# A change to a kernel

A Trainium2 kernel in Tile. Each change is traced through the code before it is run; then its result is given, and at the end why.

## The inputs

From the reference program:

~~~python
D_MODEL = 1024
BATCH = 1
SEQ = 512
DEPTH = 1
CHUNK = 64
SSD_EXPAND = 2
SSD_INNER = SSD_EXPAND * D_MODEL
SSD_HEADDIM = 64
SSD_HEADS = SSD_INNER // SSD_HEADDIM
SSD_GROUPS = 4
SSD_STATE = 128
SSD_CONV = 4
SSD_XBC = SSD_INNER + 2 * SSD_GROUPS * SSD_STATE
SSD_CHUNK = CHUNK
ATT_HEADS = 16
ATT_HEADDIM = 64
ATT_LATENT = 256
IDX_HEADS = 8
IDX_HEADDIM = 64
TOPK_MAX = 256
Q_BLOCK = 128
REL_BUCKETS = 32
REL_MAX_DIST = 128
D_FF = 2816
FFN_CONV = 3
DN_ALPHA = (2.0 * DEPTH) ** 0.25
DN_BETA = (8.0 * DEPTH) ** -0.25
LN_EPS = 1e-5
kernel_name = "hybrid_ssd_dsa_gated_deepnorm_block"
~~~

The reference program's inputs, by name, type and shape:

~~~text
x: float32 [1, 512, 1024]
ln_in_g: float32 [1024]
ln_in_b: float32 [1024]
w_in: float32 [1, 1024, 9064]
ssd_conv_w: float32 [1, 4, 3072]
ssd_conv_b: float32 [1, 3072]
ssd_dt_bias: float32 [1, 32]
ssd_A_log: float32 [1, 32]
ssd_D: float32 [1, 32]
ssd_norm_g: float32 [1, 2048]
att_kv_norm_g: float32 [1, 256]
att_w_uk: float32 [1, 16, 256, 64]
att_w_uv: float32 [1, 16, 256, 64]
idx_k_norm_g: float32 [1, 64]
idx_k_norm_b: float32 [1, 64]
rel_bias: float32 [32, 16]
w_br_ssd: float32 [1, 2048, 1024]
w_br_att: float32 [1, 1024, 1024]
w_out: float32 [1, 1024, 1024]
ln1_g: float32 [1, 1024]
ln1_b: float32 [1, 1024]
ffn_w_up: float32 [1, 1024, 5632]
ffn_conv_w: float32 [1, 3, 5632]
ffn_conv_b: float32 [1, 5632]
ffn_w_down: float32 [1, 2816, 1024]
ln2_g: float32 [1, 1024]
ln2_b: float32 [1, 1024]
~~~

## The kernel

This version passes the check below.

~~~python
import itertools
import math
import numpy as np
import concourse.bass as bass
from concourse import mybir
from concourse._compat import with_exitstack
F32 = mybir.dt.float32
F32R = mybir.dt.float32r
AF = mybir.ActivationFunctionType
OP = mybir.AluOpType
PSUM = bass.MemoryType.PSUM
DRAM = bass.MemoryType.DRAM
P = 128
T = 512
NT = T // P
D = 1024
KD = D // P
NG = 4
NH = 32
FF = 2816
KF = FF // P
AH = 16
NP = AH // 2
EPS = 1e-5
ALPHA = 2.0 ** 0.25
BIG = 1e30
TOPK = 128
UW = 384
ATT_GATES = 2
SSD_GATES = 2
PINS = ((2, 2), (3, 1), (3, 3))
IN_STEPS = (1, 1, 2, 2)
OUT_STEPS = (0, 0, 0, 2, 4)
UNITS_A = [n / 18 for n in (0, 1, 1, 4, 2)]
UNITS_B = [n / 18 for n in (1, 2, 2, 5)]
PAD = 72
NOSYNC = mybir.DependencyInfo(mybir.DependencyClass.NoSync, mybir.DependencyReason.DATA)
VECS = [("ln_in_g", KD), ("ln_in_b", KD), ("kv_g", 2), ("conv_w", 96), ("conv_b", 24), ("norm_g", 16),
        ("ln1_g", KD), ("ln1_b", KD), ("ffn_w", 132), ("ffn_b", 44)]
ROWS = [("dt_bias", NH), ("A_log", NH), ("idx_g", 64), ("idx_b", 64), ("D", NH)]
def _offsets(parts):
    o, out = 0, {}
    for name, n in parts:
        out[name] = slice(o, o + n)
        o += n
    return out, o
def bcast(ap, n, parts=P):
    return bass.AP(tensor=ap.tensor, offset=ap.offset, ap=[[0, parts], [1, n]])
def tok(i):
    return slice(i * P, (i + 1) * P)
def half_of2(h):
    return slice(h * D, (h + 1) * D)
def half_of(h):
    return slice(h * T, (h + 1) * T)
@with_exitstack
def block_kernel(ctx, tc, A, out):
    nc = tc.nc
    E = ctx.enter_context
    cst = E(tc.tile_pool(name="cst", bufs=1))
    sml = E(tc.tile_pool(name="sml", bufs=2))
    wrw = E(tc.tile_pool(name="wrw", bufs=4))
    whl = E(tc.tile_pool(name="whl", bufs=3))
    dram = E(tc.tile_pool(name="dram", bufs=1, space=DRAM))
    ps_ = E(tc.tile_pool(name="ps", bufs=1, space=PSUM))
    pad = E(tc.tile_pool(name="pad", bufs=1, side="right"))
    pad.tile([P, PAD], F32, name="pad")
    wk = E(tc.tile_pool(name="wk", bufs=1, side="right"))
    BUFS = {"k4": 2, "g4": 2, "xs": 8, "v": 6, "y8": 2, "m2": 11, "xd": 4, "cv": 3, "e2": 2, "tn": 4, "to": 2, "kl": 2}
    def wt(tag, shape, name, dtype=F32):
        return wk.tile(shape, dtype, name=name, tag=tag, bufs=BUFS[tag])
    spread = ["m2", "m2", "xd", "m2", "cv", "m2", "m2", "xd", "m2", "cv", "m2", "xd", "m2", "cv", "m2", "xd"]
    spr = [0]
    def w16(name):
        spr[0] += 1
        return wt(spread[spr[0] % 16], [P, T], name, F32R)
    def ct(shape, name, dtype=F32):
        return cst.tile(shape, dtype, name=name, tag=name)
    def st(shape, name):
        return sml.tile(shape, F32, name=name, tag=name)
    def ps(tag, bufs=1):
        return ps_.tile([P, T], F32, name="p" + tag, tag=tag, bufs=bufs)
    def acc_tile():
        return ps("acc", 3)
    def tr_tile():
        return ps("tr", 2)
    rot = [0]
    def any_tile(tags):
        rot[0] += 1
        return ps(tags[rot[0] % len(tags)])
    def v3(t, n=NT, m=P):
        return t[:, :n * m].rearrange("p (a b) -> p a b", a=n)
    def flat(t):
        return t.rearrange("p a b -> p (a b)")
    xt = []
    for i in range(NT):
        t = wt("k4" if i < 2 else "g4", [P, D], "x")
        nc.sync.dma_start(t, A["x"][tok(i)])
        xt.append(t)
    raws = [wrw.tile([P, D], F32, name="wraw", tag="wraw") for _ in range(4)]
    nc.sync.dma_start(raws[0][:, :KD * 104], A["w_small"])
    voff, vn = _offsets(VECS)
    pvec = ct([P, vn], "pvec")
    nc.sync.dma_start(pvec, A["pvec"])
    vec = {n: pvec[:, s] for n, s in voff.items()}
    for j in range(3):
        nc.sync.dma_start(raws[1 + j], A["w_qi"][j])
    roff, rn = _offsets(ROWS)
    prow = wt("m2", [P, rn], "prow")
    nc.sync.dma_start(prow, bcast(A["prow"], rn))
    row = {n: prow[:, s] for n, s in roff.items()}
    Dv = ct([P, NH // 2], "Dv")
    ones = ct([P, P], "ones")
    nc.gpsimd.memset(ones, 1.0)
    ident = ct([P, P], "ident")
    nc.gpsimd.affine_select(ident, ones, pattern=[[1, P]], base=0, channel_multiplier=-1,
                            compare_op=OP.is_equal, fill=0.0)
    mhalf = ct([P, NT], "mhalf")
    nc.gpsimd.memset(mhalf, -0.5)
    upper = ct([P, P], "upper")
    nc.gpsimd.affine_select(upper, ones, pattern=[[1, P]], base=0, channel_multiplier=-1,
                            compare_op=OP.is_ge, fill=0.0)
    lastrow = ct([P, P], "lastrow")
    nc.gpsimd.affine_select(lastrow, ones, pattern=[[0, P]], base=-(P - 1), channel_multiplier=1,
                            compare_op=OP.is_equal, fill=0.0)
    e_t = ct([P, NH], "e_t")
    nc.gpsimd.memset(e_t, math.e)
    last_pow, last_w = [None], [None]
    def rsqrt_small(src, scale, eps, n, i=0):
        v = st([P, n], f"rs_v{n}_{i}")
        nc.vector.tensor_scalar(v, src, scale, eps, OP.mult, OP.add)
        y = st([P, n], f"rs_y{n}_{i}")
        last_pow[0] = nc.gpsimd.tensor_tensor(y, v, mhalf[:, :n], OP.pow)
        return y
    def split(hi, lo, src):
        nc.scalar.activation(hi, src, AF.Copy)
        return nc.vector.tensor_tensor(lo, src, hi.bitcast(F32), OP.subtract)
    def wload(src, ahead=400, dst=None):
        cols = src.shape[1]
        with tc.high_priority(offset=ahead):
            raw = wrw.tile([P, D], F32, name="wraw", tag="wraw")
            last_w[0] = nc.sync.dma_start(raw[:, :cols], src)
            if dst is None:
                hi = whl.tile([P, D], F32R, name="whi", tag="whi")
                lo = whl.tile([P, D], F32R, name="wlo", tag="wlo")
            else:
                hi, lo = dst
            nc.scalar.activation(hi[:, :cols], raw[:, :cols], AF.Copy)
            nc.vector.tensor_tensor(lo[:, :cols], raw[:, :cols], hi[:, :cols].bitcast(F32),
                                    OP.subtract)
        return hi, lo
    def w_halves(name, s):
        with tc.high_priority(offset=400):
            raw = wrw.tile([P, D], F32, name="wraw", tag="wraw")
            last_w[0] = nc.sync.dma_start(raw, A[name][s])
            w = [[w16("wh") for _ in range(2)] for _ in range(2)]
            for h in range(2):
                split(w[0][h], w[1][h], raw[:, half_of(h)])
        return w
    def w_(name, s, **kw):
        return wload(A[name][s], **kw)
    last_pe, chain = [None], [False]
    def pe(ins):
        if chain[0] and last_pe[0] is not None:
            tc.add_manual_dep(ins, last_pe[0].name, NOSYNC, reason="order")
        last_pe[0] = ins
    def mm(p, a, b, start, stop):
        pe(nc.tensor.matmul(p, a, b, start=start, stop=stop).ins)
    def mm_t(p, a, b):
        pe(nc.tensor.transpose(p, a, b).ins)
    def mm3(p, w, ws, r, first, last):
        mm(p, w[0][:, ws], r[0], start=first, stop=False)
        mm(p, w[1][:, ws], r[0], start=False, stop=False)
        mm(p, w[0][:, ws], r[1], start=False, stop=last)
    def proj(p, w, rhs, off=0, m=P, part=None):
        n = len(rhs)
        for k in range(*(part or (0, n))):
            mm3(p, w, slice(off + k * m, off + (k + 1) * m), rhs[k], k == 0, k == n - 1)
    def proj_h(w, p=None):
        p = p or acc_tile()
        proj(p, w, hT)
        return p
    def tok_mm(p, x, w, i, h, first, last):
        for j, (a, b) in enumerate(((0, 0), (1, 0), (0, 1))):
            nc.tensor.matmul(p, x[a][:, tok(i)], w[b][h], start=first and j == 0, stop=last and j == 2)
    def halves(w):
        return [[t[:, half_of(h)] for h in range(2)] for t in w]
    def ln_stats(src, i=0):
        s = st([P, 2, 6], "ln_st")
        for j in range(2):
            nc.vector.bn_stats(s[:, j], src[:, half_of(j)])
        mv = st([P, 2], f"ln_mv{i % 4}")
        nc.vector.bn_aggr(mv, s)
        return mv, rsqrt_small(mv[:, 1:2], 1.0, EPS, 1, i)
    def rms_bcast(sqs, n):
        s4 = ps("a")
        for i in range(NT):
            for j, sq in enumerate(sqs):
                nc.tensor.matmul(s4[:, i:i + 1], sq[:, tok(i)], ones[:, 0:1],
                                 start=j == 0, stop=j == len(sqs) - 1)
        r = rsqrt_small(s4[:, :NT], 1.0 / n, EPS, NT)
        dg = wt("m2", [P, NT, P], "dg")
        nc.vector.tensor_tensor(dg, ident[:, None, :].to_broadcast([P, NT, P]),
                                r[:, :, None].to_broadcast([P, NT, P]), OP.mult)
        rb = ps("b")
        nc.tensor.matmul(rb, ones, flat(dg), start=True, stop=True)
        return rb
    def stack_parts(even, odd, p, scale, cols):
        for dst, b in ((even, 0), (odd, 64)):
            src = p[b:b + 64, cols]
            nc.scalar.activation(dst[b:b + 64], src, AF.Copy, scale=scale)
            nc.vector.scalar_tensor_tensor(dst[64 - b:P - b], src, scale, dst[b:b + 64].bitcast(F32),
                                           OP.mult, OP.subtract)
    htok_d = dram.tile([P, NT, D], F32, name="htok_d")
    ac_d = dram.tile([NH, T], F32, name="ac_d")
    ea_d = dram.tile([NH, T], F32, name="ea_d")
    rb_d = dram.tile([AH, UW], F32, name="rb_d")
    rs_d = dram.tile([AH, P, UW], F32, name="rs_d")
    ga_d = dram.tile([KD, P, T], F32, name="ga_d")
    ms_c = tc.tile_pool(name="mssd", bufs=1)
    mssd = ms_c.__enter__().tile([P, KD, T], F32, name="mssd")
    kp_c = tc.tile_pool(name="keep", bufs=1)
    kp = kp_c.__enter__()
    hhi = kp.tile([P, KD, T], F32R, name="hhi")
    hlo = kp.tile([P, KD, T], F32R, name="hlo")
    hT = [(hhi[:, k], hlo[:, k]) for k in range(KD)]
    maskt = [kp.tile([P, P * (i + 1)], F32, name=f"mask{i}", tag=f"mask{i}") for i in range(NT)]
    ckhi = kp.tile([P, 2, T], F32R, name="ckhi")
    cklo = kp.tile([P, 2, T], F32R, name="cklo")
    ckn = [(ckhi[:, k], cklo[:, k]) for k in range(2)]
    SH = [P, NT, NH]
    dt, dts, acT, cd = [kp.tile(SH, F32, name=n, tag=n) for n in ("dt", "dts", "acT", "cd")]
    m8 = kp.tile([P, 8], F32, name="m8")
    nc.scalar.activation(st([P, 1], "warm"), ones[:, :1], AF.Copy)
    line = {}
    def put(eng, i):
        if eng in line:
            tc.add_manual_dep(i.ins, line[eng].name, NOSYNC, reason="order")
        line[eng] = i.ins
        return i
    V, S, G = "vector", "scalar", "gpsimd"
    rss, mvs, nms = [], [], []
    for i, t in enumerate(xt):
        s = st([P, 2, 6], f"x_st{i}")
        for j in range(2):
            put(V, nc.vector.bn_stats(s[:, j], t[:, half_of(j)]))
        mv = st([P, 2], f"x_mv{i}")
        put(V, nc.vector.bn_aggr(mv, s))
        v, y, nm = st([P, 1], f"x_v{i}"), st([P, 1], f"x_y{i}"), st([P, 1], f"x_nm{i}")
        put(V, nc.vector.tensor_scalar(v, mv[:, 1:2], 1.0, EPS, OP.mult, OP.add))
        last_pow[0] = put(G, nc.gpsimd.tensor_tensor(y, v, mhalf[:, :1], OP.pow))
        if i < 2:
            put(V, nc.vector.tensor_scalar(nm, mv[:, 0:1], -1.0, None, OP.mult))
        mvs.append(mv), rss.append(y), nms.append(nm)
    whls = [[whl.tile([P, D], F32R, name=n, tag=n) for n in ("whi", "wlo")] for _ in range(2)]
    y8s = [flat(wt("y8", [P, 4, T], "wq", F32R)) for _ in range(2)]
    wq = [whls[0]] + [[y[:, half_of2(j)] for y in y8s] for j in range(2)] + [whls[1]]
    wcols = [slice(0, KD * 104)] + [slice(0, D)] * 3
    def w_hi(j):
        put(S, nc.scalar.activation(wq[j][0][:, wcols[j]], raws[j][:, wcols[j]], AF.Copy))
    def w_lo(j):
        c = wcols[j]
        put(V, nc.vector.tensor_tensor(wq[j][1][:, c], raws[j][:, c], wq[j][0][:, c].bitcast(F32), OP.subtract))
    chain[0] = True
    trs = [acc_tile() for _ in range(3)] + [tr_tile() for _ in range(2)] + [ps(t) for t in "abc"]
    for i, n in ((1, 6), (2, 2)):
        for _ in range(n):
            mm(trs[7][:, :P], ident, xt[i][:, :P], start=True, stop=True)
    for i, t in enumerate(xt):
        if i < 2:
            put(S, nc.scalar.activation(t, t, AF.Identity, bias=nms[i]))
            put(S, nc.scalar.activation(t, t, AF.Copy, scale=rss[i]))
        for j in range(2):
            x_ = t[:, half_of(j)]
            if i > 1:
                put(V, nc.vector.tensor_scalar(x_, x_, mvs[i][:, 0:1], rss[i], OP.subtract, OP.mult))
            for k in range(4 * j, 4 * j + 4):
                mm_t(trs[k][:, tok(i)], t[:, tok(k)], ident)
        nc.sync.dma_start(htok_d[:, i], t)
    w_hi(0)
    hfs = [wt("v", [P, T], "hf") for _ in range(2)]
    def evict(k):
        if k > 1:
            hfs.append(wt("v", [P, T], "hf"))
        g_, b_ = vec["ln_in_g"][:, k:k + 1], vec["ln_in_b"][:, k:k + 1]
        if k in (1, 3, 5):
            put(S, nc.scalar.activation(hfs[k], trs[k], AF.Identity, bias=b_, scale=g_))
        else:
            put(V, nc.vector.tensor_scalar(hfs[k], trs[k], g_, b_, OP.mult, OP.add))
    for k in range(0, KD, 2):
        evict(k)
        evict(k + 1)
        for j in (k, k + 1):
            put(S, nc.scalar.activation(hhi[:, j], hfs[j], AF.Copy))
            put(V, nc.vector.tensor_tensor(hlo[:, j], hfs[j], hhi[:, j].bitcast(F32), OP.subtract))
        if k < 6:
            w_hi(1 + k // 2)
    for j in range(4):
        w_lo(j)
    accs = [acc_tile() for _ in range(3)]
    hTq = [(a[:, P:], b[:, P:]) for a, b in hT]
    TQ = T - P
    first = [(accs[0][:104], wq[0], 104, hT), (accs[1][:, :TQ], wq[1], P, hTq), (accs[2][:, :TQ], wq[2], P, hTq)]
    def his(j, ks):
        p, w, m, r = first[j]
        for k in ks:
            for x_ in r[k]:
                mm(p, w[0][:, k * m:(k + 1) * m], x_, start=k == 0 and x_ is r[k][0], stop=False)
    his(0, (0, 1))
    his(1, (0, 1))
    for k in range(2, KD, 2):
        his(0, (k, k + 1))
        his(1, (k, k + 1))
        his(2, (k - 2, k - 1))
    his(2, (6, 7))
    for p, w, m, r in first:
        for k in range(KD):
            mm(p, w[1][:, k * m:(k + 1) * m], r[k][0], start=False, stop=k == KD - 1)
    chain[0] = False
    for b in range(2):
        hs = slice(b * 64, (b + 1) * 64)
        nc.vector.tensor_copy(Dv[hs], row["D"][hs].rearrange("p (q b) -> p b q", b=2)[:, b])
    smallT = wt("m2", [104, T], "smallT")
    nc.scalar.activation(smallT, accs[0][:104], AF.Copy)
    qis = [wt("y8", [P, 4, T - P], "qi", F32R) for _ in range(2)]
    qi = [qis[h // 4][:, h % 4] for h in range(8)]
    for j in range(2):
        stack_parts(qi[2 * j], qi[2 * j + 1], accs[1 + j], 1.0, slice(0, TQ))
    for j in range(2, 4):
        p = any_tile("abc")
        proj(p[:, :TQ], wq[3] if j == 2 else w_("w_qi", j), hTq)
        stack_parts(qi[2 * j], qi[2 * j + 1], p, 1.0, slice(0, TQ))
    smt = wt("xs", [P, NT, 104], "smt")
    tr = v3(tr_tile(), NT, 104)
    for i in range(NT):
        nc.tensor.transpose(tr[:, i], smallT[:, tok(i)], ident[:104, :104])
    nc.vector.tensor_copy(smt, tr)
    sp1 = wt("m2", [P, T], "sp1")
    wi = sp1[:, 160:192].rearrange("p (a b) -> p a b", a=NT)
    nc.vector.tensor_scalar(wi, smt[:, :, 96:104], 8.0 ** -0.5 * 64.0 ** -0.5, None, OP.mult)
    ikey = [None, None]
    def index_keys():
        mv4 = sp1[:, 192:200].rearrange("p (a b) -> p a b", a=NT)
        for i in range(NT):
            s = st([P, 6], "kst")
            nc.vector.bn_stats(s, smt[:, i, :64])
            nc.vector.bn_aggr(mv4[:, i], s)
        rs4 = rsqrt_small(mv4[:, :, 1], 1.0, EPS, NT)
        kn = wt("xs", [P, NT, 2, 64], "kn")
        for i in range(NT):
            nc.vector.tensor_scalar(kn[:, i, 0], smt[:, i, :64], mv4[:, i, 0:1], rs4[:, i:i + 1],
                                    OP.subtract, OP.mult)
        K4 = [P, NT, 64]
        nc.vector.tensor_tensor(kn[:, :, 0], kn[:, :, 0], row["idx_g"][:, None, :].to_broadcast(K4), OP.mult)
        nc.vector.tensor_tensor(kn[:, :, 1], kn[:, :, 0], row["idx_b"][:, None, :].to_broadcast(K4), OP.add)
        nc.vector.tensor_copy(kn[:, :, 0], kn[:, :, 1])
        khi, klo = [wt("xs", [P, T], n, F32R) for n in ("khi", "klo")]
        ikey[:] = khi, klo
        tr = tr_tile()
        for i in range(NT):
            nc.tensor.transpose(tr[:, tok(i)], kn[:, i].rearrange("p a b -> p (a b)"), ident)
        split(khi, klo, tr)
    def scores():
        khi, klo = ikey
        nc.vector.memset(maskt[0], 0.0)
        nc.vector.memset(maskt[0][:64, 64:], BIG)
        for i in range(1, NT):
            K = P * (i + 1)
            S = maskt[i]
            for h in range(8):
                p = any_tile("abc")
                nc.tensor.matmul(p[:, :K], qi[h][:, tok(i - 1)], khi[:, :K], start=True, stop=False)
                nc.tensor.matmul(p[:, :K], qi[h][:, tok(i - 1)], klo[:, :K], start=False, stop=True)
                r = wt("v", [P, T], "rel")
                nc.scalar.activation(r[:, :K], p[:, :K], AF.Relu)
                if h == 0:
                    nc.vector.tensor_scalar(S, r[:, :K], wi[:, i, 0:1], None, OP.mult)
                else:
                    nc.vector.scalar_tensor_tensor(S, r[:, :K], wi[:, i, h:h + 1], S, OP.mult, OP.add)
            nc.vector.memset(S[:64, K - 64:], -3.0e38)
    def decays():
        dt4 = wt("m2", [P, 4, NT, NH], "dt4")
        u, e, s, s2 = [dt4[:, c] for c in range(4)]
        a = sp1[:, :NT * NH].rearrange("p (a b) -> p a b", a=NT)
        nc.vector.tensor_tensor(u, smt[:, :, 64:96], row["dt_bias"][:, None, :].to_broadcast(SH), OP.add)
        nc.vector.scalar_tensor_tensor(e, u, -1.0, u, OP.mult, OP.max)
        nc.scalar.activation(e, e, AF.Exp, scale=-1.0)
        nc.vector.tensor_scalar(s, e, 2.0, None, OP.add)
        nc.vector.reciprocal(s, s)
        nc.vector.tensor_tensor(s, s, e, OP.mult)
        nc.vector.tensor_tensor(s2, s, s, OP.mult)
        nc.vector.tensor_scalar(e, s2, 1.0 / 15.0, None, OP.mult)
        for c in (13, 11, 9, 7, 5, 3):
            nc.vector.scalar_tensor_tensor(e, e, 1.0 / c, s2, OP.add, OP.mult)
        nc.vector.scalar_tensor_tensor(e, e, 1.0, s, OP.add, OP.mult)
        nc.vector.tensor_scalar(u, u, 0.0, None, OP.max)
        nc.vector.scalar_tensor_tensor(dt, e, 2.0, u, OP.mult, OP.add)
        eA = sp1[:, 128:160]
        with tc.issue_after(last_pow[0].ins):
            nc.gpsimd.tensor_tensor(eA, e_t, row["A_log"], OP.pow)
        nc.vector.scalar_tensor_tensor(a, dt, -1.0, eA[:, None, :].to_broadcast(SH), OP.mult, OP.mult)
        ar = wt("m2", [NH, T], "ar")
        p = ps("c")
        for c in range(NT):
            nc.tensor.matmul(p[:NH, tok(c)], a[:, c], upper, start=True, stop=True)
        nc.scalar.activation(ar, p[:NH], AF.Copy)
        nc.sync.dma_start(ac_d, ar)
        ear = wt("m2", [NH, T], "ear")
        nc.scalar.activation(ear, ar, AF.Exp)
        nc.sync.dma_start(ea_d, ear)
        p = ps("c")
        for c in range(NT):
            nc.tensor.transpose(p[:, c * NH:(c + 1) * NH], ar[:, tok(c)], ident[:NH, :NH])
        nc.vector.tensor_copy(flat(acT), p[:, :NT * NH])
        p = ps("c")
        nc.tensor.matmul(p[:, :NT * NH], lastrow, flat(acT), start=True, stop=True)
        nc.scalar.activation(flat(cd), p[:, :NT * NH], AF.Exp)
        nc.vector.tensor_tensor(flat(u), p[:, :NT * NH], flat(acT), OP.subtract)
        nc.scalar.activation(u, u, AF.Exp)
        nc.vector.tensor_tensor(dts, dt, u, OP.mult)
    def latents():
        ck = [wt("xs", [P, T], "ck") for _ in range(2)]
        cks = [wt("m2", [P, T], "cks") for _ in range(2)]
        for j in range(2):
            p = proj_h(w_("w_ckv", j))
            nc.scalar.activation(ck[j], p, AF.Copy)
            nc.scalar.activation(cks[j], p, AF.Square)
        rb = rms_bcast(cks, 256)
        for j in range(2):
            nc.vector.scalar_tensor_tensor(ck[j], ck[j], vec["kv_g"][:, j:j + 1], rb, OP.mult, OP.mult)
            split(ckhi[:, j], cklo[:, j], ck[j])
    def select(i, after):
        S = maskt[i]
        for r in range(TOPK // 8):
            if r == 0:
                with tc.issue_after(after.ins):
                    nc.vector.max(out=m8, in_=S)
            else:
                nc.vector.max(out=m8, in_=S)
            nc.vector.match_replace(out=S, in_to_replace=m8, in_values=S, imm_value=-3.4e38)
        nc.vector.tensor_scalar(S, S, -3.2e38, BIG, OP.is_ge, OP.mult)
    cwb = ct([P, 120], "cwb")
    nc.vector.tensor_scalar(cwb, pvec[:, voff["conv_w"].start:voff["conv_b"].stop], 0.5, None, OP.mult)
    ngh = ct([P, 16], "ngh")
    nc.vector.tensor_scalar(ngh, vec["norm_g"], 0.5, None, OP.mult)
    def conv_silu(dst, p, c):
        y = wt("cv", [P, T], "cv")
        nc.scalar.activation(y, p, AF.Identity, bias=cwb[:, 96 + c:97 + c], scale=cwb[:, 72 + c:73 + c])
        for k in (2, 1, 0):
            d = 3 - k
            nc.vector.scalar_tensor_tensor(y[:, d:], p[:, :T - d], cwb[:, 24 * k + c:24 * k + c + 1],
                                           y[:, d:], OP.mult, OP.add)
        nc.scalar.activation(dst, y, AF.Tanh)
        nc.vector.scalar_tensor_tensor(dst, dst, 1.0, y, OP.add, OP.mult)
    def ssd_in(g):
        bc = wt("k4", [P, 2, T], "bc")
        BT, CT = bc[:, 0], bc[:, 1]
        st_ = {"CT": CT, "xs": []}
        sins[g] = st_
        conv_silu(BT, proj_h(w_("w_xbc", 16 + g)), 16 + g)
        yield
        conv_silu(CT, proj_h(w_("w_xbc", 20 + g)), 20 + g)
        tr = v3(tr_tile())
        for c in range(NT):
            nc.tensor.transpose(tr[:, c], BT[:, tok(c)], ident)
        bt = wt("m2", [P, NT, P], "bt")
        nc.scalar.activation(bt, tr, AF.Copy)
        tr = v3(tr_tile())
        for c in range(NT):
            nc.tensor.matmul(tr[:, c], BT[:, tok(c)], CT[:, tok(c)], start=True, stop=True)
        cbm = wt("m2", [P, NT, P], "cbm")
        nc.vector.tensor_tensor(cbm, tr, upper[:, None, :].to_broadcast([P, NT, P]), OP.mult)
        st_["bt"], st_["cbm"] = bt, cbm
        yield
        for j in range(4):
            p = proj_h(w_("w_xbc", 4 * g + j))
            xj = wt("xs", [P, T], "xs")
            conv_silu(xj, p, 4 * g + j)
            st_["xs"].append(xj)
            yield
    def ssd_core(g, j):
        s_ = sins[g]
        CT, bt, cbm, x_ = s_["CT"], s_["bt"], s_["cbm"], s_["xs"][j]
        q = 4 * g + j
        h0 = 2 * q
        G = wt("g4", [P, 2, NT, P], "G")
        nc.sync.dma_start(G.rearrange("p a c l -> p a (c l)"),
                          bass.AP(tensor=ac_d.tensor, offset=ac_d.offset + h0 * T,
                                  ap=[[0, P], [T, 2], [1, T]]))
        eaB = wt("e2", [P, T], "eaB")
        for b in range(2):
            nc.sync.dma_start(eaB[b * 64:(b + 1) * 64], bcast(ea_d[h0 + b:h0 + b + 1, :], T, 64))
        tr = v3(tr_tile())
        for c in range(NT):
            nc.tensor.transpose(tr[:, c], x_[:, tok(c)], ident)
        X4, X3 = [P, NT, 2, 64], [P, NT - 1, 2, 64]
        xd = wt("xd", X4, "xd")
        xdd = wt("xd", X3, "xdd")
        tr4 = tr.rearrange("p c (h d) -> p c h d", h=2)
        hs2 = slice(h0, h0 + 2)
        nc.vector.tensor_tensor(xdd, tr4[:, :NT - 1], dts[:, :NT - 1, hs2, None].to_broadcast(X3), OP.mult)
        nc.vector.tensor_tensor(xd, tr4, dt[:, :, hs2, None].to_broadcast(X4), OP.mult)
        sp = v3(ps("a"), NT - 1)
        for c in range(NT - 1):
            nc.tensor.matmul(sp[:, c], bt[:, c], xdd[:, c].rearrange("p h d -> p (h d)"),
                             start=True, stop=True)
        pv = wt("m2", [P, NT - 1, P], "pv")
        nc.scalar.activation(pv[:, 0], sp[:, 0], AF.Copy)
        for c in range(1, NT - 1):
            for h in range(2):
                hs = slice(h * 64, (h + 1) * 64)
                nc.vector.scalar_tensor_tensor(pv[:, c, hs], pv[:, c - 1, hs],
                                               cd[:, c, h0 + h:h0 + h + 1], sp[:, c, hs],
                                               OP.mult, OP.add)
        for h in range(2):
            for c in range(NT):
                nc.vector.tensor_scalar(G[:, h, c], G[:, h, c], acT[:, c, h0 + h:h0 + h + 1], 0.0,
                                        OP.subtract, OP.min)
        nc.scalar.activation(G, G, AF.Exp)
        nc.vector.tensor_tensor(G, G, cbm[:, None].to_broadcast([P, 2, NT, P]), OP.mult)
        yo = ps("b")
        for c in range(1, NT):
            nc.tensor.matmul(yo[:, tok(c)], pv[:, c - 1], CT[:, tok(c)], start=True, stop=True)
        yd = ps("c")
        for c in range(NT):
            for h in range(2):
                nc.tensor.matmul(yd[h * 64:(h + 1) * 64, tok(c)], xd[:, c, h], G[:, h, c],
                                 start=True, stop=True)
        v = wt("v", [P, T], "v")
        nc.vector.tensor_tensor(eaB[:, P:], yo[:, P:], eaB[:, P:], OP.mult)
        last_v[0] = nc.vector.scalar_tensor_tensor(v, x_, Dv[:, q:q + 1], yd, OP.mult, OP.add)
        nc.gpsimd.tensor_tensor(v[:, P:], v[:, P:], eaB[:, P:], OP.add)
        p = proj_h(w_("w_z", q))
        zs = wt("m2", [P, T], "zs")
        nc.scalar.activation(zs, p, AF.Tanh, scale=0.5)
        nc.vector.scalar_tensor_tensor(zs, zs, 1.0, p, OP.add, OP.mult)
        nc.gpsimd.tensor_tensor(v, v, zs, OP.mult)
        if j == 0:
            s_["ssum"] = wt("m2", [P, T], "ssum")
            s_["v"] = []
            nc.scalar.activation(s_["ssum"], v, AF.Square)
        else:
            sq = wt("m2", [P, T], "sq")
            nc.scalar.activation(sq, v, AF.Square)
            nc.gpsimd.tensor_tensor(s_["ssum"], s_["ssum"], sq, OP.add)
        s_["v"].append(v)
    def ssd_norm(g):
        vs = sins[g]["v"]
        rb = rms_bcast([sins[g]["ssum"]], 4 * T)
        yhi = wt("y8", [P, 4, T], "yhi", F32R)
        ylo = wt("y8", [P, 4, T], "ylo", F32R)
        for j in range(4):
            q = 4 * g + j
            nc.vector.scalar_tensor_tensor(vs[j], vs[j], ngh[:, q:q + 1], rb, OP.mult, OP.mult)
            split(yhi[:, j], ylo[:, j], vs[j])
        return [(yhi[:, j], ylo[:, j]) for j in range(4)]
    def ssd_out(g, yg, s):
        w = w_("w_br_ssd", 4 * g + s)
        for j in range(2):
            n = 2 * s + j
            p = acc_tile()
            proj(p, w, yg, off=T * j)
            if g == 0:
                nc.scalar.activation(mssd[:, n], p, AF.Copy)
            else:
                nc.vector.tensor_tensor(mssd[:, n], mssd[:, n], p, OP.add)
    def gate(sg, w):
        nc.scalar.activation(sg, proj_h(w), AF.Tanh, scale=0.5)
    def gate_att(n):
        sg = wt("m2", [P, T], "sga")
        gate(sg, w_("w_ga", n))
        nc.sync.dma_start(ga_d[n], sg)
    def t5_rows():
        ohb = wt("m2", [32, T], "ohb")
        oh, rbias = ohb[:, :UW], ohb[:, UW:UW + AH]
        nc.sync.dma_start(oh, A["t5_onehot"])
        nc.sync.dma_start(rbias, A["rel_bias"])
        rf = wt("m2", [AH, T], "rf")
        rrow, rfar = rf[:, :UW], rf[:, UW:UW + 1]
        p = any_tile("abc")
        nc.tensor.matmul(p[:AH, :UW], rbias, oh, start=True, stop=True)
        nc.vector.tensor_copy(rfar, p[:AH, 0:1])
        nc.vector.tensor_scalar(rrow, p[:AH, :UW], rfar, -1.0, OP.subtract, OP.mult)
        nc.sync.dma_start(rb_d, rrow)
        nc.sync.dma_start(rs_d, bass.AP(tensor=rb_d.tensor, offset=rb_d.offset, ap=[[UW, AH], [0, P], [1, UW]]))
    decays()
    index_keys()
    latents()
    scores()
    sins, last_v, pins, ga = {}, [None], [], 0
    for _ in ssd_in(0):
        pass
    for g in range(NG):
        nxt = ssd_in(g + 1) if g < NG - 1 else None
        for j in range(4):
            ssd_core(g, j)
            if (g, j) in PINS:
                pins.append(last_v[0])
            if g == 1 and j == 1:
                t5_rows()
            for _ in range(IN_STEPS[j]):
                if nxt:
                    next(nxt)
                elif ga < SSD_GATES:
                    gate_att(ga)
                    ga += 1
            if g:
                if j == 0:
                    yg = ssd_norm(g - 1)
                for s in range(*OUT_STEPS[j:j + 2]):
                    ssd_out(g - 1, yg, s)
        if nxt:
            next(nxt, None)
    V = {}
    def values():
        for n in range(2):
            w = w_("w_uv", n)
            for i in range(NT):
                p = acc_tile()
                for k in range(2):
                    ws = half_of(k)
                    for j, (x_, y_) in enumerate(((ckhi, 0), (cklo, 0), (ckhi, 1))):
                        mm(p, x_[:, k, tok(i)], w[y_][:, ws], start=k == 0 and j == 0, stop=k == 1 and j == 2)
                V[i, n] = wt("xs", [P, T], "V")
                nc.scalar.activation(V[i, n], p, AF.Copy)
                yield
    yT = [None] * KD
    wk_ = [None]
    def steps(p, w, rhs, off=0):
        for k in range(len(rhs)):
            proj(p, w, rhs, off=off, part=(k, k + 1))
            if k < len(rhs) - 1:
                yield
    def pair_in(r, res):
        if r % 4 == 0:
            wk_[0] = w_("w_uk", r // 4)
        w = w_("w_q", r)
        p = acc_tile()
        yield from steps(p, wk_[0], ckn, off=256 * (r % 4))
        Kh = wt("k4", [P, 2, T], "Kh", F32R)
        Kl = [wt(t, [P, T], "Kl", F32R) for t in ("e2", "kl")]
        for hh, b in ((0, 0), (1, 64)):
            hs, os_ = slice(b, b + 64), slice(64 - b, P - b)
            nc.scalar.activation(Kh[hs, hh], p[hs], AF.Copy)
            nc.gpsimd.memset(Kl[hh][os_].bitcast(F32), 0.0)
            nc.vector.tensor_tensor(Kl[hh][hs], p[hs], Kh[hs, hh].bitcast(F32), OP.subtract)
            nc.vector.tensor_copy(Kh[os_, hh], Kh[hs, hh].bitcast(F32))
        yield
        p = acc_tile()
        yield from steps(p, w, hT)
        Q = wt("g4", [P, 2, T], "Q", F32R)
        stack_parts(Q[:, 0], Q[:, 1], p, -0.125, slice(0, T))
        res[:] = Q, Kh, Kl
        yield
    def gate_steps(n, att):
        w = w_("w_ga" if att else "w_gs", n)
        p = acc_tile()
        yield from steps(p, w, hT)
        sg = wt("m2", [P, T], "sgs")
        nc.scalar.activation(sg, p, AF.Tanh, scale=0.5)
        if att:
            nc.sync.dma_start(ga_d[n], sg)
        else:
            nc.vector.scalar_tensor_tensor(mssd[:, n], sg, 1.0, mssd[:, n], OP.add, OP.mult)
        yield
    class Head:
        def __init__(self, h, Q, Kh, Kl):
            self.qk = Q, Kh, Kl
            self.hh = h % 2
            self.toe = wt("to", [P, 2 * P], "toe")
            nc.sync.dma_start(self.toe, bass.AP(tensor=rs_d.tensor, offset=rs_d.offset + h * P * UW + P - 1,
                                                ap=[[UW - 1, P], [1, 2 * P]]))
            self.mn, self.mf, self.sm = [st([P, NT], n) for n in ("mn", "mf", "sm")]
            l01 = wt("v", [P, T], "l")
            self.L = [l01[:, :P], l01[:, P:3 * P]]
        def exp(self, i):
            Q, Kh, Kl = self.qk
            hh = self.hh
            K = P * (i + 1)
            f = max(K - 2 * P, 0)
            tm = wt("tn", [P, 2 * P], "tm")
            nc.gpsimd.tensor_tensor(tm[:, :K - f], maskt[i][:, f:], self.toe[:, 2 * P - K + f:], OP.add)
            p = tr_tile()
            mm(p[:, :K], Q[:, hh, tok(i)], Kh[:, hh, :K], start=True, stop=False)
            mm(p[:, :K], Q[:, hh, tok(i)], Kl[hh][:, :K], start=False, stop=True)
            if i > 1:
                self.L.append(wt("v", [P, T], "l"))
            l = self.L[i]
            ic = slice(i, i + 1)
            if f:
                nc.vector.tensor_tensor_reduce(l[:, :f], p[:, :f], maskt[i][:, :f], scale=1.0, scalar=3.0e38,
                                               op0=OP.add, op1=OP.min, accum_out=self.mf[:, ic])
            nc.vector.tensor_tensor_reduce(l[:, f:K], p[:, f:K], tm[:, :K - f], scale=1.0,
                                           scalar=self.mf[:, ic] if f else 3.0e38,
                                           op0=OP.add, op1=OP.min, accum_out=self.mn[:, ic])
            nc.scalar.activation(l[:, :K], l[:, :K], AF.Exp, bias=self.mn[:, ic], scale=-1.0,
                                 accum_out=self.sm[:, ic])
        def transpose(self, i):
            if i == 0:
                self.pt = wt("y8", [P, 3, T], "pt")
                self.rc = st([P, NT], "rc")
                nc.vector.reciprocal(self.rc, self.sm)
            K = P * (i + 1)
            l = self.L[i]
            nc.vector.tensor_scalar(l[:, :K], l[:, :K], self.rc[:, i:i + 1], None, OP.mult)
            tr = v3(any_tile("ab"))
            for j in range(i + 1):
                mm_t(tr[:, j], l[:, tok(j)], ident)
            m = min(i + 1, 3)
            nc.vector.tensor_copy(self.pt[:, :m, tok(i)], tr[:, :m])
            if i == 3:
                nc.scalar.activation(self.pt[:, 1, :P], tr[:, 3], AF.Copy)
    def pair_out(r, PT):
        o = ps("c")
        n, hb = divmod(2 * r, 8)
        for j in range(NT):
            for hh in range(2):
                hs = slice(hh * 64, (hh + 1) * 64)
                rhs = PT[hh][:, j, j * P:] if j < 3 else PT[hh][:, 1, :P]
                mm(o[hs, j * P:], V[j, n][:, (hb + hh) * 64:(hb + hh + 1) * 64], rhs,
                   start=j == 0, stop=j == NT - 1)
        yT[r] = (w16("yahi"), w16("yalo"))
        split(*yT[r], o)
    def drain(it):
        for _ in it:
            pass
    for i in range(1, NT):
        select(i, pins[i - 1])
    yg = ssd_norm(NG - 1)
    qkv, nxt = [], []
    drain(pair_in(0, nxt))
    for n in range(ga, KD - ATT_GATES):
        gate_att(n)
    for s in range(4):
        ssd_out(NG - 1, yg, s)
    vals = values()
    chain[0] = True
    heads, work, units, plan, done = [], iter(()), 0, 0, 0
    def fill(share):
        nonlocal plan, done
        plan += share * units
        while done < round(plan):
            next(work, None)
            done += 1
    for h in range(AH + 1):
        r, hh = divmod(h, 2)
        if hh == 0:
            drain(work)
            qkv, nxt = nxt, []
            parts = [pair_in(r + 1, nxt)] if r < NP - 1 else []
            if r < NP:
                parts.append(gate_steps(r, False))
            if r > NP - ATT_GATES:
                parts.append(gate_steps(r - 1, True))
            units = 8 * len(parts) + 2 * (r < NP - 1)
            work = itertools.chain(*parts)
            plan = done = 0
        if h < AH:
            heads.append(Head(h, *qkv))
        for i in range(NT):
            if h < AH:
                heads[h].exp(i)
            if h:
                heads[h - 1].transpose(i)
            if h == 0:
                next(vals)
                next(vals)
            fill((UNITS_A, UNITS_B)[hh][i])
        if hh == 0 and h:
            pair_out(r - 1, [x.pt for x in heads[h - 2:h]])
            fill(UNITS_A[NT])
    drain(work)
    chain[0] = False
    h1 = [wt("k4" if i < 2 else "g4", [P, D], "h1") for i in range(NT)]
    lir = {(n, j): wt("m2" if j else "e2", [P, T], "li" + n) for j in range(2) for n in "gb"}
    with tc.issue_after(last_w[0].ins):
        for (n, j), t in lir.items():
            nc.sync.dma_start(t, bcast(A["ln_in_" + n][half_of(j)], T))
        for i in range(NT):
            nc.sync.dma_start(h1[i], htok_d[:, i])
    for i in range(NT):
        for j in range(2):
            t = h1[i][:, half_of(j)]
            nc.gpsimd.tensor_tensor(t, t, lir["g", j], OP.mult)
            nc.gpsimd.tensor_tensor(t, t, lir["b", j], OP.add)
    mlos = [wt("y8", [P, 4, T], "mlo", F32R) for _ in range(2)]
    mT = []
    for n in range(KD):
        w = w_("w_br_att", n)
        sg = wt("v", [P, T], "sg")
        with tc.issue_after(last_w[0].ins):
            nc.sync.dma_start(sg, ga_d[n])
        p = acc_tile()
        proj(p, w, yT)
        nc.vector.scalar_tensor_tensor(sg, sg, 1.0, p, OP.add, OP.mult)
        nc.vector.tensor_tensor(sg, sg, mssd[:, n], OP.add)
        m = (wt("xs", [P, T], "mhi", F32R), mlos[n // 4][:, n % 4])
        nc.scalar.activation(m[0], sg, AF.Copy, scale=0.5)
        nc.vector.scalar_tensor_tensor(m[1], sg, 0.5, m[0].bitcast(F32), OP.mult, OP.subtract)
        mT.append(m)
    kp_c.__exit__(None, None, None)
    ms_c.__exit__(None, None, None)
    KR, KW = 2, 5
    h1p = E(tc.tile_pool(name="h1T", bufs=1, reuse_waits="tile"))
    h1hi, h1lo = [h1p.tile([P, KD, T], F32R, name=n, tag=n) for n in ("h1hi", "h1lo")]
    h1T = [(h1hi[:, k], h1lo[:, k]) for k in range(KD)]
    wo_c = tc.tile_pool(name="wout", bufs=1, reuse_waits="tile")
    wop = wo_c.__enter__()
    accs = [tr_tile(), tr_tile()] + [acc_tile() for _ in range(3)] + [ps(t) for t in "abc"]
    for k in range(KR):
        w = halves(w_("w_out", k))
        for i in range(NT):
            for h in range(2):
                tok_mm(accs[2 * i + h], mT[k], w, i, h, k == 0, False)
    wo = {}
    for k in range(KR, KW):
        d = [wop.tile([P, D], F32R, name=f"wo{k}{j}", tag=f"wo{k}{j}") for j in range(2)]
        wo[k] = halves(w_("w_out", k, dst=d))
    for k in range(KW, KD):
        wo[k] = w_halves("w_out", k)
    l1r = {(n, j): wt("v", [P, T], "l1" + n) for j in range(2) for n in "gb"}
    with tc.issue_after(last_w[0].ins):
        for (n, j), t in l1r.items():
            nc.sync.dma_start(t, bcast(A["ln1_" + n][half_of(j)], T))
    for i in range(NT):
        for h in range(2):
            for k in range(KR, KD):
                tok_mm(accs[2 * i + h], mT[k], wo[k], i, h, False, k == KD - 1)
            ws = half_of(h)
            nc.vector.scalar_tensor_tensor(h1[i][:, ws], h1[i][:, ws], ALPHA, accs[2 * i + h], OP.mult, OP.add)
        mv, rs = ln_stats(h1[i])
        for j in range(2):
            t = h1[i][:, half_of(j)]
            if j == 1 and i < NT - 1:
                nc.vector.tensor_scalar(t, t, mv[:, 0:1], rs, OP.subtract, OP.mult)
                nc.gpsimd.tensor_tensor(t, t, l1r["g", j], OP.mult)
                nc.gpsimd.tensor_tensor(t, t, l1r["b", j], OP.add)
            else:
                nc.vector.scalar_tensor_tensor(t, t, mv[:, 0:1], l1r["g", j], OP.subtract, OP.mult)
                nc.vector.scalar_tensor_tensor(t, t, rs, l1r["b", j], OP.mult, OP.add)
            tr = v3(tr_tile())
            for k in range(4):
                nc.tensor.transpose(tr[:, k], h1[i][:, tok(4 * j + k)], ident)
            ks = slice(4 * j, 4 * j + 4)
            split(h1hi[:, ks, tok(i)], h1lo[:, ks, tok(i)], tr)
    wo_c.__exit__(None, None, None)
    NL = 15
    fp = E(tc.tile_pool(name="f", bufs=1, reuse_waits="tile"))
    f8 = {}
    def f_tile(c):
        if c < NL:
            return fp.tile([P, T], F32R, name=f"f{c}", tag=f"f{c}")
        c -= NL
        if c < 16:
            return w16("fw")
        c -= 16
        if c < 8:
            return wt("xs", [P, T], "fx", F32R)
        c -= 8
        if c % 4 == 0:
            f8[c // 4] = wt("y8", [P, 4, T], "fy", F32R)
        return f8[c // 4][:, c % 4]
    fw, fb = vec["ffn_w"], vec["ffn_b"]
    fT = []
    def up_out(n, pa, pb):
        uv = []
        for j, p in enumerate((pa, pb)):
            c = n + j * KF
            y = wt("v", [P, T], "u")
            nc.scalar.activation(y, p, AF.Identity, bias=fb[:, c:c + 1], scale=fw[:, 88 + c:89 + c])
            for k in (1, 0):
                d = 2 - k
                nc.vector.scalar_tensor_tensor(y[:, d:], p[:, :T - d], fw[:, 44 * k + c:44 * k + c + 1],
                                               y[:, d:], OP.mult, OP.add)
            uv.append(y)
        nc.scalar.activation(uv[0], uv[0], AF.Silu)
        nc.vector.tensor_tensor(uv[0], uv[0], uv[1], OP.mult)
        f = (f_tile(2 * n), f_tile(2 * n + 1))
        split(*f, uv[0])
        fT.append(f)
    w = [w_("w_up", s) for s in range(3)]
    accs = [acc_tile() for _ in range(3)]
    for ts in (slice(0, 2 * P), slice(2 * P, T)):
        for j in range(3):
            proj(accs[j][:, ts], w[j], [[x[:, ts] for x in h] for h in h1T])
    pend = accs
    for s in range(3, 2 * KF + 1):
        if len(pend) >= 2:
            up_out(len(fT), pend[0], pend[1])
            pend = pend[2:]
        if s < 2 * KF:
            p = acc_tile() if s % 2 else any_tile("abc")
            proj(p, w_("w_up", s), h1T)
            pend.append(p)
    KL = 4
    accs = [tr_tile(), tr_tile()] + [ps(t) for t in "abc"] + [acc_tile() for _ in range(3)]
    for k in range(KF - KL):
        w = halves(w_("w_down", k))
        for i in range(NT):
            for h in range(2):
                tok_mm(accs[2 * i + h], fT[k], w, i, h, k == 0, False)
    wl = {}
    for k in range(KF - KL, KF):
        wl[k] = w_halves("w_down", k)
    l2r = {(n, j): wt("v", [P, T], "l2" + n) for j in range(2) for n in "gb"}
    with tc.issue_after(last_w[0].ins):
        for (n, j), t in l2r.items():
            nc.sync.dma_start(t, bcast(A["ln2_" + n][half_of(j)], T))
    ends = []
    def finish(i):
        mv, rs = ends[i]
        for h in range(2):
            t = h1[i][:, half_of(h)]
            if i == NT - 2 and h == 1:
                nm = st([P, 1], "nm")
                nc.vector.tensor_scalar(nm, mv[:, 0:1], -1.0, None, OP.mult)
                nc.scalar.activation(t, t, AF.Identity, bias=nm)
                nc.scalar.activation(t, t, AF.Copy, scale=rs)
                nc.gpsimd.tensor_tensor(t, t, l2r["g", h], OP.mult)
                with tc.issue_after(last_pow[0].ins):
                    nc.gpsimd.tensor_tensor(t, t, l2r["b", h], OP.add)
            else:
                nc.vector.scalar_tensor_tensor(t, t, mv[:, 0:1], l2r["g", h], OP.subtract, OP.mult)
                nc.vector.scalar_tensor_tensor(t, t, rs, l2r["b", h], OP.mult, OP.add)
            nc.sync.dma_start(out[tok(i), half_of(h)], t)
    for i in range(NT):
        for h in range(2):
            for k in range(KF - KL, KF):
                tok_mm(accs[2 * i + h], fT[k], wl[k], i, h, False, k == KF - 1)
            ws = half_of(h)
            nc.vector.scalar_tensor_tensor(h1[i][:, ws], h1[i][:, ws], ALPHA, accs[2 * i + h], OP.mult, OP.add)
        ends.append(ln_stats(h1[i], i))
        if i:
            finish(i - 1)
    finish(NT - 1)
def _tiles(w):
    K, N = w.shape
    return np.ascontiguousarray(w.reshape(K // P, P, N // P, P).transpose(2, 1, 0, 3)).reshape(N // P, P, K)
def _chan(v):
    n = v.shape[-1]
    return np.ascontiguousarray(np.moveaxis(v.reshape(-1, n // P, P), 2, 0)).reshape(P, -1)
_THR = [1, 2, 3, 4, 5, 6, 7, 8, 12, 16, 23, 32, 46, 64, 91]
def _layout(inp):
    i = {k: np.asarray(v) for k, v in inp.items()}
    w = i["w_in"][0]
    o = np.cumsum([0, 2048, 3072, 32, 1024, 256, 512, 64, 8, 1024, 1024])
    z, xbc, dt, q, ckv, qi, ki, wi, gs, ga = [w[:, a:b] for a, b in zip(o[:-1], o[1:])]
    A = {"x": i["x"][0], "w_qi": _tiles(qi), "w_ckv": _tiles(ckv), "w_xbc": _tiles(xbc), "w_z": _tiles(z),
         "w_q": _tiles(q), "w_gs": _tiles(gs), "w_ga": _tiles(ga)}
    sm = np.concatenate([ki, dt, wi], 1).reshape(KD, P, 104)
    A["w_small"] = np.ascontiguousarray(sm.transpose(1, 0, 2)).reshape(P, KD * 104)
    br = i["w_br_ssd"][0].reshape(NG, 4, P, KD, P).transpose(0, 3, 2, 1, 4)
    A["w_br_ssd"] = np.ascontiguousarray(br.reshape(NG, 4, 2, P, T).transpose(0, 1, 3, 2, 4)).reshape(16, P, D)
    uk = i["att_w_uk"][0].reshape(2, 4, 2, 2, P, 64)
    A["w_uk"] = np.ascontiguousarray(uk.transpose(0, 4, 1, 3, 2, 5)).reshape(2, P, D)
    uv = i["att_w_uv"][0].reshape(2, 8, 2, P, 64)
    A["w_uv"] = np.ascontiguousarray(uv.transpose(0, 3, 2, 1, 4)).reshape(2, P, D)
    A["w_br_att"] = _tiles(i["w_br_att"][0])
    A["w_out"] = i["w_out"][0].reshape(KD, P, D)
    up = _tiles(i["ffn_w_up"][0]).reshape(2, KF, P, D)
    A["w_up"] = np.ascontiguousarray(up.transpose(1, 0, 2, 3)).reshape(2 * KF, P, D)
    A["w_down"] = i["ffn_w_down"][0].reshape(KF, P, D)
    vecs = {"ln_in_g": i["ln_in_g"], "ln_in_b": i["ln_in_b"], "kv_g": i["att_kv_norm_g"][0],
            "conv_w": i["ssd_conv_w"][0], "conv_b": i["ssd_conv_b"][0], "norm_g": i["ssd_norm_g"][0],
            "ln1_g": i["ln1_g"][0], "ln1_b": i["ln1_b"][0], "ffn_w": i["ffn_conv_w"][0],
            "ffn_b": i["ffn_conv_b"][0]}
    A["pvec"] = np.concatenate([_chan(vecs[n]) for n, _ in VECS], 1)
    rows = {"dt_bias": i["ssd_dt_bias"], "A_log": i["ssd_A_log"], "idx_g": i["idx_k_norm_g"],
            "idx_b": i["idx_k_norm_b"], "D": i["ssd_D"]}
    A["prow"] = np.concatenate([rows[n][0] for n, _ in ROWS])
    A["ln_in_g"], A["ln_in_b"] = i["ln_in_g"], i["ln_in_b"]
    for n in ("ln1", "ln2"):
        A[n + "_g"], A[n + "_b"] = i[n + "_g"][0], i[n + "_b"][0]
    A["rel_bias"] = i["rel_bias"]
    rel = np.arange(UW) - 255
    n = np.abs(rel)
    b = (n[:, None] >= np.array(_THR)[None]).sum(1) + np.where(rel > 0, 16, 0)
    A["t5_onehot"] = (np.arange(32)[:, None] == b[None]).astype(np.float32)
    return A
def kernel(**inputs):
    import concourse.bacc as _bacc
    import concourse.tile as _tile
    from concourse.bass_utils import run_bass_kernel_spmd as _run
    nc = _bacc.Bacc("TRN2", target_bir_lowering=False, num_devices=1, dynamic_dma_scratch_size=1024)
    arrays, args = {}, {}
    for name, a in _layout(inputs).items():
        a = np.ascontiguousarray(a)
        arrays[f"in_{name}_dram"] = a
        args[name] = nc.dram_tensor(f"in_{name}_dram", a.shape, mybir.dt.from_np(a.dtype),
                                    kind="ExternalInput").ap()
    out = nc.dram_tensor("out_0_dram", (T, D), F32, kind="ExternalOutput").ap()
    with _tile.TileContext(nc, schedule_with_timeline_sim=True) as tc:
        block_kernel(tc, args, out)
    r = _run(nc, [arrays], core_ids=[0])
    return r.results[0]["out_0_dram"].reshape(1, T, D)
~~~

## The check

Each version is built for the chip and then run in the instruction-level simulator with its race detector on. The run must end, and the outputs must be finite and agree with the reference within bounds. A version can fail by a data race, a semaphore race, a deadlock, NaN or inf, wrong values, a read of memory that it has not written, or a refusal by the build. The simulator fills memory that was never written with NaN and refuses most reads of bytes that still belong to an earlier tile. Tile gives a tile its slot at its first write; tiles of one tag take their slots in the order in which the code first writes them, while other ready work may be reordered; a deadlock over slots is found when the kernel is built. The race detector takes semaphore waits and drains, with what follows from them, as order. Queue order serves between TensorE's matmuls and transposes, except in the row-tile case below; on another engine it does not order a compute instruction's write after an earlier compute instruction's read, whatever the distance. It also counts as data races, when nothing orders them, two engines on one PSUM bank and 32-partition quadrant, reads included; two matmuls from different row tiles of one tiling mode into one bank and quadrant; and two Pool instructions in which different Q7 cores both read or both write the same 16 partitions, the cores being counted from each operand's start partition. A wait on an engine's compute instruction covers its earlier compute instructions. Most reads of SBUF or PSUM bytes last written under another tensor's name are refused, padding included.

## Change 1, to the kernel above

~~~diff
--- before.py
+++ after.py
@@ -198,11 +198,9 @@
                 nc.tensor.matmul(s4[:, i:i + 1], sq[:, tok(i)], ones[:, 0:1],
                                  start=j == 0, stop=j == len(sqs) - 1)
         r = rsqrt_small(s4[:, :NT], 1.0 / n, EPS, NT)
-        dg = wt("m2", [P, NT, P], "dg")
-        nc.vector.tensor_tensor(dg, ident[:, None, :].to_broadcast([P, NT, P]),
-                                r[:, :, None].to_broadcast([P, NT, P]), OP.mult)
         rb = ps("b")
-        nc.tensor.matmul(rb, ones, flat(dg), start=True, stop=True)
+        for i in range(NT):
+            nc.tensor.transpose(rb[:, tok(i)], r[:, i:i + 1].to_broadcast([P, P]), ident)
         return rb
     def stack_parts(even, odd, p, scale, cols):
         for dst, b in ((even, 0), (odd, 64)):
@@ -513,9 +511,9 @@
                                                OP.mult, OP.add)
         for h in range(2):
             for c in range(NT):
-                nc.vector.tensor_scalar(G[:, h, c], G[:, h, c], acT[:, c, h0 + h:h0 + h + 1], 0.0,
-                                        OP.subtract, OP.min)
-        nc.scalar.activation(G, G, AF.Exp)
+                nc.scalar.activation(G[:, h, c], G[:, h, c], AF.Relu, bias=acT[:, c, h0 + h:h0 + h + 1],
+                                     scale=-1.0)
+        nc.scalar.activation(G, G, AF.Exp, scale=-1.0)
         nc.vector.tensor_tensor(G, G, cbm[:, None].to_broadcast([P, 2, NT, P]), OP.mult)
         yo = ps("b")
         for c in range(1, NT):
@@ -583,8 +581,8 @@
         nc.sync.dma_start(rb_d, rrow)
         nc.sync.dma_start(rs_d, bass.AP(tensor=rb_d.tensor, offset=rb_d.offset, ap=[[UW, AH], [0, P], [1, UW]]))
     decays()
+    latents()
     index_keys()
-    latents()
     scores()
     sins, last_v, pins, ga = {}, [None], [], 0
     for _ in ssd_in(0):
~~~

### Trace

1. Inventory, in diff order.
 - `rms_bcast`: the `dg` tile (tag "m2") and its VectorE multiply go. The single `ones` matmul into bank "b" becomes four PE transposes of `r[:, i:i+1].to_broadcast([P, P])` against `ident`.
 - `ssd_core`: eight VectorE subtract/min operations on `G` become eight ScalarE Relu operations with bias `acT[...]` and scale -1.0. The Exp over `G` gains scale -1.0.
 - Call order: `latents()` now precedes `index_keys()`. Tags touched include "xs", "m2", `rs_v4_0`, `rs_y4_0`, PSUM "a", "b", "tr".

2. Does the transpose give the old `rb`? Old: rb[m, i*128+n] = sum over p of 1 * ident[p,n] * r[p,i] = r[n,i]. New: a transpose is in.T @ identity, with in[p,m] = r[p,i] for every m, so out[m,n] = r[n,i]. For i=0 it fills columns 0..127, for i=2 256..383, for i=3 384..511. All 512 columns and 128 partitions are written before `rb` is read. The values are equal.

3. Are the operands legal? `r` is an fp32 SBUF tile [128,4]; the slice is [128,1] and its free step becomes 0 with count 128. Dim 0 still steps one row, which is the partition rule in the Trainium skill's SBUF page. The output is fp32 in one 2 KiB bank at byte offsets 0, 512, 1024 and 1536. The step limit quoted for fast weight load spans zero and excludes fp32 anyway. Input and output dtypes match, as a transpose that writes its input dtype uncast needs.

4. Can four transposes in one bank spoil each other? Each may clear the bank's written-bits, but the Trainium skill's PSUM page says bits are cleared, not data, and notes that four packed transposes are fine because nothing accumulates. All run on TensorE in one row tile. The next user of "b" is a new tile and gets Tile's release wait.

5. Is `r` ready for PE? `y` is written by `nc.gpsimd.tensor_tensor(y, v, mhalf[:, :n], OP.pow)`. Its reader was VectorE and is now TensorE; Tile tracks the read of that tile and inserts a Pool-to-PE wait. The tag has 2 slots, and a later `rs_y4_0` that takes the first one's slot waits for the transposes that read the first. No manual edge named `dg` or its multiply. These calls also come before `chain[0] = True` of the attention phase, so no PE chain is bent.

6. `G` arithmetic. Old: min(G - a, 0), then exp. New: activation computes func(scale*in + bias), so Relu(a - G) = max(a - G, 0), then exp(-max(a - G, 0)) = exp(min(G - a, 0)). With G=-5, a=-2: Relu(3)=3, exp(-3); old: min(-3,0), the same. With G=-1, a=-2: Relu(-1)=0, exp(0)=1; the same. The sign is right and overflow stays blocked.

7. Coverage and operands for `G`: h=0,1 and c=0..3 give eight [128,128] blocks. `acT[:, c, h0+h:h0+h+1]` is [128,1] fp32, with head index 0 at q=0 and 31 at q=15. `acT` is fully written in `decays` through `flat(acT)`. The DMA into `G` completes before Relu by Tile's wait, and Relu to Exp on the same tile is a tracked same-engine dependency. Relu is filler in every activation set. `last_v` and the pins sit on a later VectorE operation that remains.

8. Does the swap read anything early? `latents` needs `hT`, `kv_g`, `w_ckv`, `ones` and `mhalf`, plus `ident`: all made earlier. `scores` reads `ikey`, which `index_keys` still sets beforehand. `sp1` columns 192..199 for `mv4` do not overlap `wi` at 160..191, the decay `a` at 0..127 or `eA` at 128..159.

9. Slots after the swap. Tag "xs": `smt`, `ck`, `ck`, `kn`, `khi`, `klo`, then two `xs` fill 8; the third waits until one of these is released, and `smt`, for one, has its last readers in `index_keys`, which need no "xs" tile after `kn`. `khi` and `klo` live until `scores`, which takes none. Tag "m2": `prow`, `smallT`, `sp1`, `dt4`, `ar`, `ear`, `cks`, `cks`, then `bt`, `cbm`: ten of 11 even if nothing is freed, with `prow` held a little longer but `dg` absent. No cycle over slots.

10. PSUM in the swap: `latents` uses "acc", "a" and "b"; `index_keys` uses "tr". The `rot` counter moves in neither, so `scores` takes the same a/b/c sequence. The weight tags keep their order, as `index_keys` loads none.

11. Weighing: both rewrites are algebraic identities and the reorder respects its producers. The riskiest new access is the zero-step transpose operand from `r`; step 3 covers its form, and the tracked Pool write in step 5 closes its order. A builder objection to that operand is the remaining doubt. The forecast is a pass.

Verdict before the run: it passes the check (chance of passing: 88 in 100).

### Result

The version passed the check. It also gave the right result on a Trainium2 chip.

## Why change 1 passed

A near version produced NaN or inf:

~~~text
NonfiniteError: dt.float32@G_1288_set+512:[[1024, 128], [1, 128]]_acted has 772 nonfinite elements, 4.7119140625%
~~~

From that version to this one:

~~~diff
--- before.py
+++ after.py
@@ -409,9 +409,9 @@
         for c in range(NT):
             nc.tensor.transpose(p[:, c * NH:(c + 1) * NH], ar[:, tok(c)], ident[:NH, :NH])
-        nc.vector.tensor_scalar(flat(acT), p[:, :NT * NH], -1.0, None, OP.mult)
+        nc.vector.tensor_copy(flat(acT), p[:, :NT * NH])
         p = ps("c")
         nc.tensor.matmul(p[:, :NT * NH], lastrow, flat(acT), start=True, stop=True)
-        nc.scalar.activation(flat(cd), p[:, :NT * NH], AF.Exp, scale=-1.0)
-        nc.vector.tensor_tensor(flat(u), flat(acT), p[:, :NT * NH], OP.subtract)
+        nc.scalar.activation(flat(cd), p[:, :NT * NH], AF.Exp)
+        nc.vector.tensor_tensor(flat(u), p[:, :NT * NH], flat(acT), OP.subtract)
         nc.scalar.activation(u, u, AF.Exp)
         nc.vector.tensor_tensor(dts, dt, u, OP.mult)
@@ -512,7 +512,8 @@
         for h in range(2):
             for c in range(NT):
-                nc.scalar.activation(G[:, h, c], G[:, h, c], AF.Exp, bias=acT[:, c, h0 + h:h0 + h + 1])
-        for h in range(2):
-            nc.vector.scalar_tensor_tensor(G[:, h], G[:, h], 1.0, cbm, OP.min, OP.mult)
+                nc.scalar.activation(G[:, h, c], G[:, h, c], AF.Relu, bias=acT[:, c, h0 + h:h0 + h + 1],
+                                     scale=-1.0)
+        nc.scalar.activation(G, G, AF.Exp, scale=-1.0)
+        nc.vector.tensor_tensor(G, G, cbm[:, None].to_broadcast([P, 2, NT, P]), OP.mult)
         yo = ps("b")
         for c in range(1, NT):
~~~

The easiest place to break was the exponential in `ssd_core`. For tokens that `upper` masks out (l < s in a chunk), `G` minus `acT` is positive and can be large. The old line clamped it with `OP.min` against 0.0 before the exponential. The new `AF.Relu` with `scale=-1.0` and bias `acT` gives max(a - G, 0), and `AF.Exp, scale=-1.0` gives exp(min(G - a, 0)), at most 1. Multiplying by `cbm` then gives zero for masked entries.

The near version applied `AF.Exp` directly to G - a, with `acT` negated, and clamped only afterwards in `scalar_tensor_tensor(G[:, h], G[:, h], 1.0, cbm, OP.min, OP.mult)`. The message fits: offset 512 in rows of 1024 is block h=1, c=0 of `G`, and 772 of 16384 elements is 4.7119%. The check rejects the nonfinite ACTIVATE result, although inf would be clamped to 1 by the next line in arithmetic (not run on a chip).

The four transposes are sound too: each gives r[n, i] on every row, and together they fill all 512 columns. The deciding rule, clamp before the exponential, comes from the message and the code; the form func(scale * in + bias) comes from the Trainium skill.

The trace in hindsight. The forecast was right. Step 6 decided it: it worked both signs, 3 to exp(-3) and -1 to 0, and closed with "overflow stays blocked", which is exactly what the near version lacks. Recounting confirms the transposed columns 0..511, head indices 0 to 31, six early "xs" tiles plus two, and ten "m2" tiles of 11. The result settles the remaining doubt in step 11, that the builder might object to the zero-step transpose operand: it was accepted, and the chip result was right. No step rested on left-out lines. The trace ranked that operand as riskiest, while the near version shows the clamp order to be the place that breaks.

To carry over. When a clamp and an exponential move between engines, check that the clamp still comes before the exponential for masked entries, since a later min or zero mask does not save an intermediate inf from the check.
